# A change to a kernel

A Trainium2 kernel in raw Bass. Each change is traced through the code before it is run; then its result is given, and at the end why.

## The inputs

From the reference program:

~~~python
D_MODEL = 2048
BATCH = 1
SEQ = 256
DEPTH = 1
D_MIX = D_MODEL
D_A = D_MIX // 4
D_B = D_MIX // 4
D_C = D_MIX // 4
D_D = D_MIX // 4
GDN_HEAD_DIM = 128
GDN_HEADS = D_A // GDN_HEAD_DIM
GDN_CONV = 4
GDN_CHUNK = 64
GDN_CHUNK_LOG2 = 6
LRU_BLOCKS = 8
LRU_BLOCK_DIM = D_B // LRU_BLOCKS
LRU_CONV = 4
LRU_C = 8.0
SGU_GROUPS = 4
SGU_GROUP_DIM = D_C // SGU_GROUPS
SGU_CHUNK = 128
SCONV_WIDTH = 3
D_FF = (D_MODEL * 11) // 4
FFN_CONV = 3
IN_SIZES = (D_A, D_A, D_A, D_A, GDN_HEADS, GDN_HEADS, D_B, D_B, 2 * D_C, D_D, D_D, D_D)
N_IN = 4 * D_A + 2 * GDN_HEADS + 2 * D_B + 2 * D_C + 3 * D_D
EPS = 1e-6
HEAD_DIM = 128
ROPE_DIM = HEAD_DIM // 4
ROPE_THETA = 500000.0
BLK = 128
RMS_EPS = 1e-6
DIL_GROUPS = ((128, 1), (512, 4), (2048, 16))
N_DIL_GROUPS = len(DIL_GROUPS)
DIL_HEADS = 4
DIL_WIDTH = N_DIL_GROUPS * DIL_HEADS * HEAD_DIM
DIL_OUT = DIL_HEADS * HEAD_DIM
DIFF_HEADS = 4
DIFF_QK = DIFF_HEADS * 2 * HEAD_DIM
DIFF_OUT = DIFF_HEADS * 2 * HEAD_DIM
D_FF_2 = 5632
def setup_inputs(seed=0):
    out = dict(first_inputs(seed))
    for name, value in second_inputs(seed + 1).items():
        if name != "x":
            out[name + "_2"] = value
    return out
def setup_inputs(seed=0):
    import zlib
    import numpy as np
    out = dict(_drawn_inputs(seed))
    spreads = {}
    factors = {'lru_ba': 8.0,
     'lru_bx': 8.0,
     'sgu_ln_b': 8.0,
     'ffn_conv_b': 6.243,
     'ffn1_norm_2': 8.0,
     'mix_norm_2': 7.817,
     'dil_q_norm_2': 8.0,
     'dil_k_norm_2': 8.0,
     'diff_q_norm_2': 8.0,
     'diff_k_norm_2': 8.0,
     'diff_lk1_2': 8.0,
     'diff_lk2_2': 3.39,
     'diff_subln_2': 8.0,
     'ffn2_norm_2': 8.0}
    for name, (base, spread) in spreads.items():
        noise = np.random.default_rng([zlib.crc32(name.encode()), seed]).standard_normal(out[name].shape)
        drawn = base * np.exp(spread * noise) if base else spread * noise
        out[name] = jnp.asarray(drawn.astype(out[name].dtype))
    for name, factor in factors.items():
        out[name] = (out[name] * factor).astype(out[name].dtype)
    return out
~~~

## The kernel

This version passes the check below. Parts that the changes do not touch are left out, as marked.

~~~python
from contextlib import ExitStack
import numpy as np
import concourse.bass as bass
from concourse import mybir
F32 = mybir.dt.float32
F32R = mybir.dt.float32r
I32 = mybir.dt.int32
ALU = mybir.AluOpType
ACT = mybir.ActivationFunctionType
AX = mybir.AxisListType.X
P = 128
S = 256
DM = 2048
KT = DM // P
EPS = 1e-6
KG = 8
SLOTS = 4
HEADS = 4
FF_TILES = 5632 // P
PAD = 4
# ... lines 21 to 33 left out
CONSTS = {}
# ... lines 35 to 37 left out
    CONSTS[_name] = (_at, _n)
# ... lines 39 to 51 left out
class Product:
    def __init__(self, bodies, tiles, source, first=None, parts=None, woven=False):
        self.bodies, self.tiles, self.source = bodies, tiles, source
        self.first, self.parts = first or [0] * len(tiles), parts
        self.chunks = [(t, k0, min(KG, nk - k0)) for t, nk in enumerate(tiles) for k0 in range(0, nk, KG)]
        self.woven = woven
        self.per_body = len(self.chunks)
        assert not woven or tiles == [2 * KG, 2 * KG]
        assert self.per_body % SLOTS == 0 and len(tiles) % 2 == 0
        self.chunk0 = self.tile0 = self.scaled0 = None
    def place(self, core, scaled=False, unscaled=0):
        self.chunk0, self.tile0, self.scaled0 = core.chunk, core.tile, core.scaled - unscaled
        core.chunk += self.bodies * self.per_body
        core.tile += self.bodies * len(self.tiles)
        if scaled:
            core.scaled += self.bodies * len(self.tiles) - unscaled
        return self
    def of_body(self, i):
        if self.woven and isinstance(i, int) and i == 0:
            return sorted(self.chunks, key=lambda c: (c[1], c[0]))
        return self.chunks
    def of_tile(self, t, i=None):
        return [(u, c) for u, c in enumerate(self.of_body(i)) if c[0] == t]
    def taken_at(self, i):
        if self.woven and isinstance(i, int) and i == 0:
            return {1: 0, 3: 1}
        return {self.of_tile(t)[-1][0]: t for t in range(len(self.tiles))}
# ... lines 79 to 83 left out
        self.flat, self.at = flat, 0
# ... lines 85 to 93 left out
class Core:
    def __init__(self, nc, ctx, d):
# ... lines 96 to 114 left out
        self.vec = self.sb("vectors", [P, N_VECTORS], F32)
        self.const = self.sb("constants", [P, N_CONSTS], F32)
        self.scratch = self.sb("stage_scratch", [P, SCRATCH], F32)
        self.acc = self.scale_bank = None
        self.first_loaded, self.rest_loaded = self.sem("first_loaded"), self.sem("rest_loaded")
        self.loaded = [self.sem(f"weights_loaded{s}") for s in range(SLOTS)]
        self.x_loaded = [self.sem(f"x_loaded{g}") for g in range(KT // 4)]
# ... lines 122 to 124 left out
        self.acc_free = self.sem("acc_free")
        self.cross_ready = self.sem("cross_ready")
        self.z_free = self.sem("z_free")
# ... lines 128 to 146 left out
        self.parts = 0
# ... lines 148 to 171 left out
    def v(self, name, j=0, n=1):
        c = VECTORS[name][0] + j
        return self.vec[:, c:c + n] if isinstance(c, int) else self.vec[:, bass.ds(c, n)]
    def c(self, name):
        c, n = CONSTS[name]
        return self.const[:, c:c + n]
def load_chunk(core, sp, prod, i, u):
    t, k0, nk = prod.of_body(i)[u]
    n = i * prod.per_body + (prod.chunk0 + u)
# ... lines 181 to 189 stand in the diff
    with sp.Fori(0, prod.bodies - ahead) as i:
        for u in range(2 * SLOTS, per + 2 * SLOTS):
            load_chunk(core, sp, prod, i + u // per, u % per)
    for u in range((prod.bodies - ahead) * per + 2 * SLOTS, prod.bodies * per + 2 * SLOTS):
        if u < prod.bodies * per:
            load_chunk(core, sp, prod, u // per, u % per)
        elif following is not None:
            v = u - prod.bodies * per
            load_chunk(core, sp, following, v // following.per_body, v % following.per_body)
def split_high(core, act, n, slot, nk):
    act.wait_ge(core.loaded[slot], n[0])
    act.wait_ge(core.slots_free, n[1] + 1)
    core.nc.scalar.activation(core.high[:, slot, 0:nk, :].rearrange("p a b -> p (a b)"),
                              core.raw[:, slot, 0:nk * P], ACT.Copy).then_inc(core.high_ready, 1)
def split_low(core, dve, n, slot, nk):
    dve.wait_ge(core.high_ready, n[1] + 1)
    core.nc.vector.tensor_tensor(core.low[:, slot, 0:nk, :].rearrange("p a b -> p (a b)"),
                                 core.raw[:, slot, 0:nk * P],
                                 core.high[:, slot, 0:nk, :].rearrange("p a b -> p (a b)").bitcast(F32),
                                 ALU.subtract).then_inc(core.low_ready, 1)
def steps(core, eng, prod, split, lo=0, hi=None, following=None, hold=False):
    hi = prod.bodies if hi is None else hi
    per = prod.per_body
    def body(i, final):
        taken_at = prod.taken_at(i)
        for u in range(per):
# ... lines 216 to 219 left out
            if source is not None and not (hold and final and u == per - 1):
                nk = source.chunks[v % per if source is prod else v - per][2]
# ... lines 222 to 224 left out
    last = hi - 1 if ends else hi
# ... lines 226 to 235 left out
def multiply(core, pe, prod, acc, i, t, before=None, beside=None):
# ... lines 237 to 250 left out
    for u, (_, k0, nk) in own:
        pe.wait_ge(core.low_ready, i * prod.per_body + (prod.chunk0 + u + 1))
        for pair in range(0, nk, 2):
# ... lines 254 to 257 left out
def multiply_pair(core, prod, acc, t, u, pair, k0, before):
    _, _, nk = next(c for c in prod.chunks if c[0] == t and c[1] == k0)
    parts = core.h if prod.parts is None else prod.parts
# ... lines 261 to 267 left out
        core.last = core.nc.tensor.matmul(acc[:, t % 2, 0, :], core.low[:, u % SLOTS, k, :],
                                          parts[:, prod.first[t] + k0 + k, 0, :],
                                          start=False, stop=(k0 + k == prod.tiles[t] - 1))
def pe_steps(core, pe, prod, acc, lo=0, hi=None, before=None):
# ... lines 272 to 293 left out
def multiply_all(core, pe, prod, acc, before=None):
    for _ in pe_steps(core, pe, prod, acc, before=before):
        pass
def beside_product(core, eng, prod, split, following, take, beside):
    per = prod.per_body
    for i in range(prod.bodies):
        for t in range(len(prod.tiles)):
            own = prod.of_tile(t)
            for j, (u, _) in enumerate(own):
# ... lines 303 to 306 left out
                nk = source.chunks[v % per if source is prod else v - per][2]
# ... lines 308 to 312 left out
def take_cross(core, act, prod, acc, i, t):
    last = prod.of_tile(t, i)[-1][0]
    act.wait_ge(core.slots_free, i * prod.per_body + (SLOTS + prod.chunk0 + last + 1))
# ... lines 316 to 329 left out
def with_previous(core, eng, prod, split, following, hold=False):
# ... lines 331 to 334 left out
def square_tile(core, act, src, base, i, n, t):
    act.wait_ge(core.squares_used, i * n + (base + t + 1))
    core.carry_wait(act)
    core.nc.scalar.activation(core.sq[:, t % 2, :], src, ACT.Square).then_inc(core.squared, 1)
def add_squares(core, pool, prod, base, all_but_last=False):
# ... lines 340 to 356 left out
class TokenScale:
    def __init__(self, core, sum_):
        self.core, self.sum, self.norm = core, sum_, core.norms
# ... lines 360 to 372 left out
        self.base, self.tiles = base, tiles
        self.sum_done = (self.core.squares_used, base + KT + 2)
        return self
    def sum_total(self, pe):
        core = self.core
        pe.wait_ge(core.squares_used, self.squares + 2)
        core.nc.tensor.matmul(self.sum, core.c("ones"), core.total[:, :], start=True, stop=True).then_inc(core.summed, 1)
    def sum_total_and_last(self, pe):
        core = self.core
        pe.wait_ge(core.squares_used, self.squares + 1)
        core.nc.tensor.matmul(self.sum, core.c("ones"), core.total[:, :], start=True, stop=False)
        pe.wait_ge(core.squared, self.squares)
        core.nc.tensor.matmul(self.sum, core.c("ones"), core.sq[:, 1, :], start=False, stop=True).then_inc(core.squares_used, 1)
    def sum_tile(self, pe, k):
        core = self.core
        pe.wait_ge(core.squared, self.base + k + 1)
        core.nc.tensor.matmul(self.sum, core.c("ones"), self.tiles[:, k, :], start=(k == 0),
                              stop=(k == KT - 1)).then_inc(core.squares_used, 1)
# ... lines 391 to 395 left out
        core = self.core
# ... lines 397 to 399 left out
        core = self.core
# ... lines 401 to 422 left out
        self.core, self.sources, self.base = core, sources, core.parts
# ... lines 424 to 432 left out
class Normed:
    def __init__(self, core, gain, how, y=None, y_gain=None, squares=None):
        self.core, self.gain, self.how, self.y, self.y_gain, self.x_squares = core, gain, how, y, y_gain, squares
# ... lines 436 to 438 left out
        if how == "prepared":
# ... lines 440 to 442 left out
        self.base, self.xs, self.ys = core.parts, core.xs, core.ys
        self.parts = core.parts - KT
    def passed(self):
        core = self.core
        if self.how != "prepared":
            core.parts += KT
            core.squares += KT
        if self.how == "residual":
# ... lines 451 to 454 left out
    def act(self, act):
        core = self.core
        if self.how == "residual":
            self.y_scale.root(act)
# ... lines 459 to 466 stand in the diff
                high_part(core, act, k, core.x[:, k, :], self.g(k))
                if self.how == "loaded" and k // 4 % 2:
# ... lines 469 to 477 stand in the diff
            eng.wait_ge(core.squared, self.scale.base + k)
            core.carry_wait(eng)
        op(self.x_squares[:, k, :], core.x[:, k, :]).then_inc(core.squared, 1)
    def dve(self, dve):
        core = self.core
        if self.how == "loaded":
            for k in range(KT):
                dve.wait_ge(core.x_loaded[k // 4], 16)
# ... lines 486 to 488 left out
                if k == 7:
                    split_low(core, dve, (16, 1), 1, KG)
            for u in range(2, SLOTS):
                split_low(core, dve, (16, u), u, KG)
        elif self.how == "residual":
# ... lines 494 to 509 left out
    def on(self, pe):
        if self.how == "prepared":
            return lambda t, k: pe.wait_ge(self.core.part_low, self.parts + k + 1) if t == 0 else None
# ... lines 513 to 520 left out
def plain_product_stage(core, prod, operand, out, following, first=None):
# ... lines 522 to 553 left out
        add_squares(core, pool, prod, base, all_but_last=True)
# ... lines 555 to 613 left out
def product_add_stage(core, prod, factor, following, next_gain=None, first=None, x_in=None):
    nc = core.nc
    n = len(prod.tiles)
    squares, xs, parts = core.squares, core.xs, core.parts
# ... lines 618 to 659 left out
def conv_ffn_up_stage(core, prod, operand_of, g_parts, following):
# ... lines 661 to 665 left out
    conv, gelu, g = tail[:, 0:2, :], tail[:, 2, :], tail[:, 3, :]
# ... lines 667 to 680 left out
    def scalar(act):
# ... lines 682 to 685 left out
        def activate(i):
            act.wait_ge(conv_ready, i * 2 + 3)
            nc.scalar.activation(gelu, conv[:, 0, :], ACT.Gelu_apprx_tanh).then_inc(core.activated, 1)
# ... lines 689 to 711 left out
    def vector(dve):
        def convolve(i, t):
            dve.wait_ge(biased_ready, i * 2 + (t + 1))
            nc.vector.scalar_tensor_tensor(conv[:, t, :], hidden[:, t, PAD - 1:PAD - 1 + S], tap(i, t, 1),
                                           conv[:, t, :], ALU.mult, ALU.add).then_inc(own, 1)
            dve.wait_ge(own, i * 2 + (t + 1))
            nc.vector.scalar_tensor_tensor(conv[:, t, :], hidden[:, t, PAD - 2:PAD - 2 + S], tap(i, t, 0),
                                           conv[:, t, :], ALU.mult, ALU.add).then_inc(conv_ready, 1)
        def gated(i):
            dve.wait_ge(core.activated, i + (base + 1))
            dve.wait_ge(conv_ready, i * 2 + 4)
            nc.vector.tensor_tensor(g, gelu, conv[:, 1, :], ALU.mult).then_inc(core.product_ready, 1)
# ... lines 724 to 828 left out
                operand.after_first(pe)
    operand.passed()
    core.pairs += prod.bodies
    return Programs(sync=sync, gpsimd=gpsimd, scalar=scalar, vector=vector, tensor=tensor)
# ... lines 833 to 841 stand in the diff
            load_chunk(core, sp, first, u // first.per_body, u % first.per_body)
    def tensor(pe):
# ... lines 844 to 854 stand in the diff
        dve.sem_inc(core.acc_free, 2)
        split_low(core, dve, (16, 0), 0, first.chunks[0][2])
        dve.wait_ge(core.first_loaded, 32)
    def gpsimd(pool):
# ... lines 859 to 862 left out
Q, K_, V, LRU_X, LRU_G, SGU_V, SGU_U, SC_C, SC_H, SC_B, Z = (4 * j for j in range(11))
PROJ_TILES = 44
PROJ_ORDER = [*range(0, 12), *range(16, 24), *range(28, 32), *range(24, 28), *range(36, 44), *range(32, 36), *range(12, 16)]
MIXED = (LRU_X, SGU_U, SC_C, Z)
UNITS = HEADS * HALVES
HD = 128
CHUNK = 64
# ... lines 870 to 878 left out
    def at(self, n):
        while self.n < n:
            self.n += 1
            yield
class Mixers:
    def __init__(self, core, prod, proj, parts):
        self.core, self.nc, self.prod, self.proj = core, core.nc, prod, proj
        self.parts, self.base = parts, core.parts + KT
# ... lines 887 to 894 left out
        (self.diag, self.gate_sums, self.cols_out, self.ecols, self.masked, self.pool_done, self.scored, self.kk_used,
         self.n_ready, self.transposed, self.weighed, self.taken, self.p_ready, self.pp_done, self.ppt_done,
         self.pt_ready, self.tt_done, self.tt_ready, self.w_done, self.w_out, self.ws_done, self.vn_ready,
         self.o_done, self.st_done, self.o_out, self.state_ready) = (
            core.sem(f"delta_{s}") for s in
                ("diag", "gate_sums", "cols_out", "ecols", "masked", "pool_done", "scored", "kk_used",
                 "n_ready", "transposed", "weighed", "taken", "p_ready", "pp_done", "ppt_done", "pt_ready",
                 "tt_done", "tt_ready", "w_done", "w_out", "ws_done", "vn_ready", "o_done", "st_done",
                 "o_out", "state_ready"))
        (self.centred, self.channel_sums, self.gelu_done, self.lru_acted, self.lru_args, self.lru_gates,
         self.mixed, self.out_done, self.rx_done, self.sc_done, self.sc_own, self.sg_done, self.sq_done,
         self.stat_ready, self.stat_root, self.sv_out, self.v_ready, self.z_mixed) = (
            core.sem(f"mix_{s}") for s in
                ("centred", "channel_sums", "gelu_done", "lru_acted", "lru_args", "lru_gates",
                 "mixed", "out_done", "rx_done", "sc_done", "sc_own", "sg_done", "sq_done", "stat_ready",
                 "stat_root", "sv_out", "v_ready", "z_mixed"))
        flat = core.arena[:, :, :].rearrange("p k s -> p (k s)")
        first = Region(flat[:, 0:LRU_X * (PAD + S)])
        kbg, kg, vb = (first.take(UNITS, P) for _ in range(3))
        rest = Region(flat[:, PROJ_TILES * (PAD + S):])
        self.conv, self.rows = rest.take(16, S), rest.take(8 + 512)
        egrow, decay, attnT, TT, pt0, pw0 = (rest.take(UNITS, P) for _ in range(6))
        self.lru_r = rest.take(4, S)
        parts_at = core.arena_at + 4 * (PROJ_TILES * (PAD + S) + rest.at)
        parts_at += -parts_at % 32
        assert parts_at + 16 * 2 * 2 * HEADS * 4 <= core.arena_at + ARENA_TILES * S * 4
        self.ba_parts = core.nc.alloc_sbuf_tensor_at("ba_halves", [P, KT, 2, 2 * HEADS], F32R, offset=parts_at)
# ... lines 922 to 928 stand in the diff
        self.w_ba = Region(core.scratch[:, 264:392]).take(KT, 2 * HEADS)
        self.state = Region(core.scratch[:, 392:904]).take(HEADS, HD)
        self.lru_i = core.sb("lru_i", [P, 4, S], F32)
        self.lru_w = core.sb("lru_w", [P, 2, 4, P], F32)
# ... lines 933 to 936 left out
        self.beta_e = core.sb("beta_e", [P, HALVES, HEADS], F32)
        self.exp_a = core.sb("exp_a", [P, HEADS], F32)
        self.scales = core.sb("ba_scales", [P, HALVES], F32)
        self.ba2 = core.sb("ba_products", [P, HALVES, 4 * HEADS], F32)
        self.ba = core.sb("ba", [P, HALVES, 2 * HEADS], F32)
        self.cols = core.sb("delta_cols", [P, 6, UNITS], F32)
        self.ends = core.sb("delta_ends", [P, UNITS, 2], F32)
        self.g, self.beta = (core.sb(f"small_{n}", [P, HEADS, HALVES], F32) for n in ("g", "beta"))
        self.lru_c = core.sb("small_lru_c", [P, 4], F32)
        self.var, self.tmp, self.root = core.sq[:, 0, :], core.sq[:, 1, :], core.total[:, :]
        self.pa, self.pb, self.pn = core.wide[0], core.wide[1], core.scale_bank
# ... lines 948 to 952 left out
    def tiles(self, at, n=4):
        return self.proj[:, at:at + n, PAD:PAD + S]
# ... lines 955 to 967 left out
    def sync(self, sp):
        core = self.core
        sp.dma_start(self.w_ba[:, :, :], core.d["w_ba"]).then_inc(self.ba_in, 16)
        sp.dma_start(self.rows[:, 0:HEADS], core.d["a_log"].partition_broadcast(P)).then_inc(self.rows_in, 16)
        sp.dma_start(self.rows[:, HEADS:2 * HEADS], core.d["dt_bias"].partition_broadcast(P)).then_inc(self.rows_in, 16)
        sp.dma_start(self.rows[:, 8:8 + 512], core.d["sgu_b"].partition_broadcast(P)).then_inc(self.rows_in, 16)
# ... lines 974 to 980 left out
    def tensor(self, pe, h_scale, dots_taken):
        nc, core, s = self.nc, self.core, Slots()
        pa, pb, pm, pn = self.pa, self.pb, self.pm, self.pn
        pw, pt, TT = self.pw, self.pt, self.TT
        qT, kT, vT = self.qT, self.kT, self.vT
        def delta(n):
            half, r = n // 2, n % 2
            return half, slice(CHUNK * r, CHUNK * r + CHUNK)
        def powers(it):
# ... lines 990 to 994 left out
            for u in range(UNITS):
                last = nc.tensor.matmul(pa[:, u, :], pt[old][:, u, :], pw[old][:, u, :], start=True, stop=True)
            last.then_inc(self.pp_done, 1)
            if it < ITER - 1:
                for u in range(UNITS):
                    last = nc.tensor.matmul(pb[:, u, :], pw[old][:, u, :], pt[old][:, u, :], start=True, stop=True)
                last.then_inc(self.ppt_done, 1)
        def times_power(it):
            pe.wait_ge(self.p_ready, it + 2)
            for u in range(UNITS):
                last = nc.tensor.matmul(pa[:, u, :], pw[1 - it % 2][:, u, :], TT[:, u, :], start=True, stop=True)
            last.then_inc(self.tt_done, 1)
        def state_part(n):
# ... lines 1008 to 1014 stand in the diff
            half, rows = delta(n)
# ... lines 1016 to 1029 stand in the diff
            for j in range(4):
                last = nc.tensor.matmul((pm, pn)[j // 2][:, j % 2, :], self.lru_w[:, m, j, :], self.conv[:, 12 + j, :],
                                        start=True, stop=True)
            last.then_inc(self.rx_done, 1)
        def channel_sum(out, src):
            for j in range(4):
                last = nc.tensor.matmul(out, core.c("ones"), src[:, j, :], start=(j == 0), stop=(j == 3))
            return last
        def head_squares(i):
            pe.wait_ge(self.squared, i + 1)
            at = slice(4 * (i % 2), 4 * (i % 2) + 4)
            nc.tensor.matmul((pa, pb)[i // 2][:, at, :], core.c("ones"), (self.q_sq, self.k_sq)[i // 2][:, at, :],
# ... lines 1042 to 1045 left out
        for half in range(HALVES):
            last = nc.tensor.matmul(self.p_rs[:, half:half + 1], core.rs[:, half * P:(half + 1) * P], core.c("ident")[:, 0:1],
# ... lines 1048 to 1050 left out
        for turn in range(8):
            yield from s.at(11 + turn)
            half, at = turn // 4, slice(turn // 4 * P, (turn // 4 + 1) * P)
            for k in range(4 * (turn % 4), 4 * (turn % 4) + 4):
                nc.tensor.matmul(self.p_ba[:, half, :], core.h[:, k, 0, at], self.ba_parts[:, k, :, :].rearrange("p a g -> p (a g)"),
                                 start=(k == 0), stop=False)
                last = nc.tensor.matmul(self.p_ba[:, half, 0:2 * HEADS], core.h[:, k, 1, at], self.ba_parts[:, k, 0, :],
# ... lines 1058 to 1062 left out
            yield from s.at(4 * i + 11)
            head_squares(i)
        yield from s.at(34)
        pe.wait_ge(self.gates_ready, 3)
        g8 = self.g[:, :, :].rearrange("p h a -> p (h a)")
# ... lines 1068 to 1074 stand in the diff
                at = slice(4 * g, 4 * g + 4)
                last = nc.tensor.matmul(out[:, at, :], core.c("ones"), rhs[:, at, :], start=True, stop=True)
            last.then_inc(self.gate_sums, 1)
        yield from s.at(38)
        pe.wait_ge(self.normed, 2)
        pe.wait_ge(self.masked, 1)
        pe.wait_ge(self.ecols, 3)
# ... lines 1082 to 1093 stand in the diff
        last.then_inc(self.transposed, 1)
        yield from s.at(42)
        pe.wait_ge(self.n_ready, 2)
        for u in range(UNITS):
            last = nc.tensor.transpose(pa[:, u, :], kT[:, u, :], core.c("ident"))
        last.then_inc(self.transposed, 1)
        for it in range(ITER):
# ... lines 1101 to 1105 left out
            if it == ITER - 1:
                pe.wait_ge(self.silu_done, 5)
                for u in range(UNITS):
                    last = nc.tensor.transpose(pb[:, u, :], vT[:, u, :], core.c("ident"))
# ... lines 1110 to 1114 left out
        for u in range(UNITS):
            last = nc.tensor.matmul(pa[:, u, :], self.kbg[:, u, :], TT[:, u, :], start=True, stop=True)
        last.then_inc(self.w_done, 1)
# ... lines 1118 to 1123 left out
        for u in range(UNITS):
            last = nc.tensor.matmul(pb[:, u, :], TT[:, u, :], self.vb[:, u, :], start=True, stop=True)
        last.then_inc(self.w_done, 1)
        yield from s.at(56)
        pe.wait_ge(self.w_out, 1)
        state_part(0)
        pe.wait_ge(self.lru_gates, 4)
# ... lines 1131 to 1137 stand in the diff
        yield from s.at(58)
        state_part(1)
        yield from s.at(59)
        outputs(1)
        yield from s.at(60)
        state_part(2)
        pe.wait_ge(self.sq_done, 1)
# ... lines 1145 to 1149 left out
        yield from s.at(63)
        outputs(3)
        yield from s.at(65)
        pe.wait_ge(self.squared, 5)
        for g in range(2):
# ... lines 1155 to 1161 stand in the diff
            for half in range(HALVES):
# ... lines 1163 to 1169 stand in the diff
        yield from s.at(68)
        pe.wait_ge(self.w_ready, 1)
        pe.wait_ge(self.sv_out, 2)
        for g in range(4):
            for half in range(HALVES):
                last = nc.tensor.matmul((pm, pn)[g // 2][:, g % 2, half * P:(half + 1) * P],
                                        self.lru_i[:, g, half * P:(half + 1) * P], self.sgu_w[:, g, :], start=True, stop=True)
# ... lines 1177 to 1179 left out
        pe.wait_ge(self.sq_done, 3)
# ... lines 1181 to 1183 left out
        pe.wait_ge(self.sq_done, 4)
        channel_sum(self.p_stat[:, 0, :], self.lru_i).then_inc(self.channel_sums, 1)
    def scalar(self, act):
        nc, core, s = self.nc, self.core, Slots()
        pa, pb, pm, pn = self.pa, self.pb, self.pm, self.pn
        conv, cols = self.conv, self.cols
        gcol, tot, ecol, kgs, bec, left = (cols[:, j, :] for j in range(6))
        beta8 = self.beta[:, :, :].rearrange("p h a -> p (h a)")
        def next_power(it):
            act.wait_ge(self.pp_done, it + 1)
            nc.scalar.activation(self.pw[1 - it % 2], pa[:, :, :], ACT.Copy).then_inc(self.p_ready, 1)
        def take_o(n):
            act.wait_ge(self.o_done, n + 1)
            nc.scalar.activation(self.oT.rearrange("p (h a) c -> p h (a c)", a=HALVES)[:, :, n * CHUNK:(n + 1) * CHUNK],
                                 pb[:, 0:HEADS, 0:CHUNK], ACT.Copy).then_inc(self.o_out, 1)
# ... lines 1199 to 1209 left out
        for i in range(4):
# ... lines 1211 to 1213 left out
            nc.scalar.activation(conv[:, at, :], conv[:, at, :], ACT.Silu).then_inc(self.silu_done, 1)
            yield from s.at(4 * i + 9)
            act.wait_ge(self.silu_done, i + 1)
            nc.scalar.activation(sq, self.by_unit(conv[:, at, :]), ACT.Square).then_inc(self.squared, 1)
# ... lines 1218 to 1227 left out
        nc.scalar.activation(self.beta_e[:, :, :], self.ba[:, :, 0:HEADS], ACT.Exp, scale=-1.0).then_inc(self.gate_exp, 1)
        nc.scalar.activation(self.exp_a[:, :], self.rows[:, 0:HEADS], ACT.Exp).then_inc(self.gate_exp, 1)
# ... lines 1230 to 1234 left out
        nc.scalar.activation(self.egrow, pa[:, :, :], ACT.Exp).then_inc(self.ecols, 1)
        nc.scalar.activation(self.decay, self.decay, ACT.Exp).then_inc(self.ecols, 1)
        yield from s.at(41)
        act.wait_ge(self.transposed, 1)
        nc.scalar.activation(self.pw[0], pb[:, :, :], ACT.Copy).then_inc(self.p_ready, 1)
# ... lines 1240 to 1246 left out
        act.wait_ge(self.pool_done, 2)
# ... lines 1248 to 1254 left out
        nc.scalar.activation(conv[:, 8:12, :], conv[:, 8:12, :], ACT.Silu).then_inc(self.silu_done, 1)
# ... lines 1256 to 1267 left out
        act.wait_ge(self.w_done, 1)
        nc.scalar.activation(self.wT, pa[:, :, :], ACT.Copy).then_inc(self.w_out, 1)
# ... lines 1270 to 1279 left out
        nc.scalar.activation(self.tiles(LRU_X), self.lru_r, ACT.Exp).then_inc(self.lru_acted, 1)
        nc.scalar.activation(self.lru_r, self.lru_r, ACT.Tanh).then_inc(self.lru_acted, 1)
        act.wait_ge(self.centred, 1)
        nc.scalar.activation(self.spare4, self.tiles(SGU_V), ACT.Square).then_inc(self.sq_done, 1)
# ... lines 1284 to 1290 left out
        take_o(3)
        yield from s.at(64)
        act.wait_ge(self.o_out, S // CHUNK)
        nc.scalar.activation(self.o_squares, self.oT, ACT.Square).then_inc(self.squared, 1)
# ... lines 1295 to 1305 stand in the diff
        act.wait_ge(self.out_done, 2)
        nc.scalar.activation(self.lru_r, self.tiles(SGU_U), ACT.Square).then_inc(self.sq_done, 1)
        yield from s.at(73)
        for k in range(4):
# ... lines 1310 to 1319 left out
        act.wait_ge(self.out_done, 3)
        nc.scalar.activation(self.lru_i[:, :, :], self.tiles(SC_C), ACT.Square).then_inc(self.sq_done, 1)
# ... lines 1322 to 1329 left out
    def part_high(self, act, k):
# ... lines 1331 to 1334 left out
        self.nc.scalar.activation(self.parts[:, k, 0, :], self.sources[k], ACT.Copy).then_inc(self.core.part_high, 1)
# ... lines 1336 to 1345 left out
    def vector(self, dve):
        nc, core, s = self.nc, self.core, Slots()
        pa, pb, pm, pn = self.pa, self.pb, self.pm, self.pn
        conv, cols, proj = self.conv, self.cols, self.proj
# ... lines 1350 to 1377 left out
        def next_pt(it):
            dve.wait_ge(self.ppt_done, it + 1)
            nc.vector.tensor_copy(pt[1 - it % 2], pb[:, :, :]).then_inc(self.pt_ready, 1)
        def add_power(it):
            dve.wait_ge(self.tt_done, it + 1)
            dve.wait_ge(self.tt_ready, it + 1)
            nc.vector.tensor_tensor(TT, pa[:, :, :], TT, ALU.add).then_inc(self.tt_ready, 1)
        def new_values(n):
            half, r = n // 2, n % 2
# ... lines 1387 to 1393 stand in the diff
            dve.wait_ge(self.st_done, n + 1)
            for h in range(HEADS):
                last = nc.vector.scalar_tensor_tensor(self.state[:, h, :], self.state[:, h, :],
                                                      self.ends[:, 2 * h + half, r:r + 1], pa[:, HEADS + h, :],
# ... lines 1398 to 1431 left out
        nc.vector.tensor_scalar(self.q_var, pa[:, :, :], EPS, None, ALU.add).then_inc(self.var_ready, 1)
# ... lines 1433 to 1435 left out
        for half in range(HALVES):
# ... lines 1437 to 1449 left out
        nc.vector.tensor_scalar(self.k_var, pb[:, :, :], EPS, None, ALU.add).then_inc(self.var_ready, 1)
# ... lines 1451 to 1470 left out
        nc.vector.scalar_tensor_tensor(
            self.g[:, :, :].rearrange("p h a -> p a h"), sp_in[:, 0:8].rearrange("p (a h) -> p a h", a=HALVES),
            -1.0, self.exp_a[:, :].unsqueeze(1).to_broadcast([P, HALVES, HEADS]), ALU.mult, ALU.mult).then_inc(self.gates_ready, 1)
# ... lines 1474 to 1491 left out
        nc.vector.memset(self.state[:, :, :], 0.0).then_inc(self.state_ready, 1)
# ... lines 1493 to 1506 left out
        nc.vector.tensor_tensor(TT, self.decay, over_units(core.c("causal64")), ALU.mult).then_inc(self.masked, 1)
        nc.vector.tensor_copy(self.ends[:, :, :], self.egrow.rearrange("p u (r c) -> p u r c", r=2)[:, :, :, CHUNK - 1]).then_inc(self.masked, 1)
        yield from s.at(39)
        dve.wait_ge(self.scored, 1)
        dve.wait_ge(self.pool_done, 1)
        nc.vector.tensor_tensor(pt[0], pa[:, :, :], pt[0], ALU.mult).then_inc(self.kk_used, 1)
# ... lines 1513 to 1515 left out
        nc.vector.tensor_tensor(pt[0], pb[:, :, :], pt[0], ALU.mult).then_inc(self.n_ready, 1)
# ... lines 1517 to 1519 left out
        nc.vector.tensor_tensor(self.attnT, pa[:, :, :], TT, ALU.mult).then_inc(self.n_ready, 1)
# ... lines 1521 to 1525 left out
        nc.vector.tensor_tensor(self.kg, pa[:, :, :], each_column(kgs), ALU.mult).then_inc(self.taken, 1)
        self.body_in(dve, LRU_X + 3)
        for it in range(ITER):
# ... lines 1529 to 1541 left out
        dve.wait_ge(self.w_done, 2)
        nc.vector.tensor_copy(self.u_sb, pb[:, :, :]).then_inc(self.taken, 1)
# ... lines 1544 to 1593 left out
        nc.vector.tensor_tensor(a, t, self.tiles(LRU_G), ALU.mult).then_inc(self.out_done, 1)
# ... lines 1595 to 1607 left out
        nc.vector.tensor_tensor(gelu_u, gelu_v, gelu_u, ALU.mult).then_inc(self.out_done, 1)
# ... lines 1609 to 1622 left out
        dve.wait_ge(self.vn_ready, S // CHUNK)
        dve.wait_ge(self.summed, 5)
        nc.vector.tensor_scalar(self.o_mean, pa[:, :, :], 1.0 / HD, EPS, ALU.mult, ALU.add).then_inc(self.var_ready, 1)
        for step in range(3):
# ... lines 1627 to 1630 left out
            if step == 1:
# ... lines 1632 to 1634 left out
                nc.vector.tensor_tensor(held, held, self.tiles(SC_B), ALU.mult).then_inc(self.out_done, 1)
        yield from s.at(82)
        own.settle()
        nc.vector.scalar_tensor_tensor(self.o_n, self.oT, core.v("gdn_norm"), self.o_n, ALU.mult, ALU.mult).then_inc(self.normed, 1)
# ... lines 1639 to 1648 left out
    def gpsimd(self, pool):
        nc, core, s = self.nc, self.core, Slots()
# ... lines 1651 to 1663 left out
            steps.add(nc.gpsimd.tensor_tensor(out[:, at:at + 2, :], out[:, at:at + 2, :], tap[:, at:at + 2, :], ALU.add))
        yield from s.at(18)
        pool.wait_ge(self.ecols, 4)
        nc.gpsimd.tensor_tensor(self.pt[0], self.decay, core.c("neg_strict64").unsqueeze(1).to_broadcast([P, UNITS, P]),
                                ALU.mult).then_inc(self.pool_done, 1)
# ... lines 1669 to 1674 stand in the diff
        weigh(0, 0)
        yield from s.at(34)
        weigh(0, 1)
        add_tap(0)
# ... lines 1679 to 1692 left out
        self.core, self.mixers = core, mixers
# ... lines 1694 to 1718 left out
class Rotary:
    def __init__(self, core, memory):
        self.core, self.nc = core, core.nc
# ... lines 1722 to 1731 left out
        nc, core, ang, turns, trig = self.nc, self.core, self.ang, self.turns, self.core.trig
# ... lines 1733 to 1750 left out
    def dot(self, pe):
        pe.wait_ge(self.dot_in, 2)
        self.nc.tensor.matmul(self.p_dot, self.core.c("ones"), self.dots, start=True, stop=True).then_inc(self.dot_done, 1)
# ... lines 1754 to 1759 left out
        nc, core, trig, lam, exps = self.nc, self.core, self.core.trig, self.core.lam, self.exps
# ... lines 1761 to 1766 left out
class Attention:
    SCALE = HD ** -0.5
    UNITS = [(False, h, a) for h in range(HEADS) for a in range(HALVES)] + \
            [(True, h, a) for h in range(HEADS) for a in range(HALVES)]
    def __init__(self, core, proj, lam, memory):
        self.core, self.nc, self.proj, self.lam = core, core.nc, proj, lam
# ... lines 1773 to 1818 left out
    def weigh_values(self, pe, n):
        diff, h, a = self.UNITS[n]
        pe.wait_ge(self.pt_out, n + 1)
        if n:
            pe.wait_ge(self.out_done, n)
# ... lines 1824 to 1833 left out
            last = self.nc.tensor.matmul(self.p_s[:, h, :], self.core.c("ones"), self.proj[:, DV + h, :],
                                         start=True, stop=True)
# ... lines 1836 to 1854 left out
        at = (slice(None), slice(0, self.mats(diff)), slice(0, a + 1), slice(None))
# ... lines 1856 to 1858 left out
    def take_out(self, act, n):
# ... lines 1860 to 1863 left out
        self.nc.scalar.activation(self.proj[:, t:t + ne, a * P:(a + 1) * P], self.p_o[:, 0:ne, :],
                                  ACT.Copy).then_inc(self.out_done, 1)
    def square_heads(self, act):
        act.wait_ge(self.out_done, len(self.UNITS))
        for e in range(2):
            heads = self.proj[:, FQ:FQ + 8, :].rearrange("p (h e) s -> p h e s", e=2)[:, :, e, :]
            self.nc.scalar.activation(self.proj[:, DV + 4 * e:DV + 4 * e + 4, :], heads, ACT.Square).then_inc(self.sq_ready, 1)
# ... lines 1871 to 1920 left out
class Branches:
    N = 12
    def __init__(self, core, proj, attention, parts):
        self.core, self.attention, self.parts, self.base = core, attention, parts, core.parts
        self.sources = [proj[:, t, :] for t in (*range(DQ, DQ + 4), *range(FK, FK + 8))]
        core.parts += self.N
    def high(self, act, ks):
        for k in ks:
# ... lines 1929 to 1932 left out
            self.core.nc.scalar.activation(self.parts[:, k, 0, :], self.sources[k], ACT.Copy).then_inc(self.core.part_high, 1)
# ... lines 1934 to 1943 left out
def mix_in_stage(core, prod, operand_of, proj, trig, lam, branch_parts, following):
# ... lines 1945 to 1961 left out
    UNITS, LAST_V, DIL_UNITS = len(attention.UNITS), QK_BODIES + V_BODIES, HEADS * HALVES
# ... lines 1963 to 1965 left out
    def pair(m):
# ... lines 1967 to 1971 left out
    def scalar(act):
# ... lines 1973 to 1981 left out
        def head_step(i, t):
            if t == 0:
                taken(core, act, prod, i - 1, 1)
                nc.scalar.activation(sq, pair(i - 1), ACT.Square).then_inc(squared, 1)
# ... lines 1986 to 2123 left out
    def tensor(pe):
# ... lines 2125 to 2128 left out
        for i, t in pe_steps(core, pe, prod, acc, 1, 1 + QK_BODIES):
            if t == 0:
                pe.wait_ge(squared, i)
                nc.tensor.matmul(p_sq[:, :, :], core.c("ones"), sq, start=True, stop=True).then_inc(summed, 1)
# ... lines 2133 to 2215 left out
def constants():
    t = np.arange(P)
    same = t[:, None] // CHUNK == t[None, :] // CHUNK
    parts = {
        "ident": np.eye(P), "ones": np.ones((P, P)),
# ... lines 2221 to 2225 left out
    return np.concatenate([np.asarray(parts[n], np.float32) for n in CONSTS], axis=1)
# ... lines 2227 to 2229 left out
    seen = [(dist >= 0) & (dist <= window) & (dist % dilation == 0) for window, dilation in DILATIONS] + [dist >= 0]
    return np.where(np.stack(seen, axis=2), 0.0, MASKED).astype(np.float32)
def whole(nc, d, out):
    def tiles_of(name, tile):
        def source(i, t, k0, nk):
            return d[name][tile(i, t)][:, k0:k0 + nk, :].rearrange("p a b -> p (a b)")
        return source
    def pair(i, t):
        return 2 * i + t
# ... lines 2239 to 2246 stand in the diff
            return Product(FF_TILES, [KT, KT], source, woven=woven)
        def branch_source(i, t, k0, nk):
            name = ("w_dil_branch_2", "w_diff_branch_2")[t % 2]
            return d[name][2 * i + t // 2][:, k0:k0 + nk, :].rearrange("p a b -> p (a b)")
# ... lines 2251 to 2257 stand in the diff
        p_down1 = proj_product("ffn1_w_down_2", KT, FF_TILES, g_parts).place(core)
        p_in2 = proj_product("w_in_2", MIX_TILES).place(core, scaled=True, unscaled=DV)
        branch_parts = core.over(core.arena_at + 4 * S * 4, "branch_halves", Branches.N)
        p_branch = Product(KT // 2, [4, 8, 4, 8], branch_source, first=[0, 4, 0, 4], parts=branch_parts).place(core)
        p_out2 = proj_product("w_out_2", KT, parts=y_parts).place(core)
        p_up2 = gate_up_product(2).place(core, scaled=True)
        p_down2 = proj_product("ffn2_w_down_2", KT, FF_TILES, g_parts).place(core)
# ... lines 2265 to 2270 left out
        mixers = Mixers(core, p_in, proj, mixed_parts)
        w_in = w_in_stage(core, p_in, mixers, lambda i, t: proj[:, 2 * i + t, PAD:PAD + S], p_out, proj[:, :, 0:PAD])
        w_out = plain_product_stage(core, p_out, Mixed(core, mixers), lambda i, t: core.arena[:, 2 * i + t, :], p_up)
# ... lines 2274 to 2361 left out
def kernel(**inputs):
# ... lines 2363 to 2380 left out
    arrays["w_out"] = weight_tiles(np.roll(a["w_out"][0], -512, axis=0))
    vectors = {
# ... lines 2383 to 2405 left out
~~~

## The check

Each version is built for the chip and then run in the instruction-level simulator with its race detector on. The run must end, and the outputs must be finite and agree with the reference within bounds. A version can fail by a data race, a semaphore race, a deadlock, NaN or inf, wrong values, a read of memory that it has not written, or a refusal by the build. The simulator fills memory that was never written with NaN and refuses most reads of bytes that still belong to an earlier tile. The race detector takes semaphore waits and drains, with what follows from them, as order. Queue order serves between TensorE's matmuls and transposes, except in the row-tile case below; on another engine it does not order a compute instruction's write after an earlier compute instruction's read, whatever the distance. It also counts as data races, when nothing orders them, two engines on one PSUM bank and 32-partition quadrant, reads included; two matmuls from different row tiles of one tiling mode into one bank and quadrant; and two Pool instructions in which different Q7 cores both read or both write the same 16 partitions, the cores being counted from each operand's start partition. A wait on an engine's compute instruction covers its earlier compute instructions. Most reads of SBUF or PSUM bytes last written under another tensor's name are refused, padding included.

## Change 1, to the kernel above

~~~diff
--- before.py
+++ after.py
@@ -181,9 +181,6 @@
     if not (isinstance(n, int) and n < SLOTS):
         sp.wait_ge(core.low_ready, n - (SLOTS - 1))
     sp.dma_start(core.raw[:, u % SLOTS, 0:nk * P], prod.source(i, t, k0, nk)).then_inc(core.loaded[u % SLOTS], 16)
-def prefetch(core, sp, prod):
-    for u in range(SLOTS):
-        load_chunk(core, sp, prod, 0, u)
 def stream(core, sp, prod, following):
     per = prod.per_body
     ahead = -(-2 * SLOTS // per)
@@ -459,8 +456,8 @@
         if self.how != "prepared":
             for k in range(KT):
                 if self.how == "loaded":
-                    if k == 4:
-                        split_high(core, act, (16, 1), 1, KG)
+                    if k in (4, 8, 12):
+                        split_high(core, act, (16, k // 4), k // 4, KG)
                     act.wait_ge(core.x_loaded[k // 4], 16)
                 if self.how == "residual":
                     act.wait_ge(core.x_ready, self.xs + k + 1)
@@ -469,9 +466,6 @@
                     self.square(act, k, lambda sq, x: core.nc.scalar.activation(sq, x, ACT.Square))
                 if self.how == "residual":
                     core.nc.scalar.activation(self.x_squares[:, k, :], core.x[:, k, :], ACT.Square).then_inc(core.squared, 1)
-            if self.how == "loaded":
-                for u in range(2, SLOTS):
-                    split_high(core, act, (16, u), u, KG)
     def square(self, eng, k, op):
         core = self.core
         if k and k % 4 == 0:
@@ -833,9 +827,15 @@
 def start_stage(core, first):
     nc = core.nc
     def sync(sp):
-        prefetch(core, sp, first)
+        ones, rest = CONSTS["ones"][0], CONSTS["ones"][0] + P
+        sp.dma_start(core.vec[:, 0:16], core.d["vectors"][:, 0:16]).then_inc(core.first_loaded, 16)
+        sp.dma_start(core.const[:, ones:rest], core.d["consts"][:, ones:rest]).then_inc(core.first_loaded, 16)
+        for chunks, groups in (((0,), (0,)), ((1,), (1, 2)), ((2,), (3,)), ((3,), ())):
+            for u in chunks:
+                load_chunk(core, sp, first, 0, u)
+            for g in groups:
+                sp.dma_start(core.x[:, 4 * g:4 * g + 4, :], core.d["x"][:, 4 * g:4 * g + 4, :]).then_inc(core.x_loaded[g], 16)
         sp.dma_start(core.vec[:, 16:], core.d["vectors"][:, 16:]).then_inc(core.rest_loaded, 16)
-        ones, rest = CONSTS["ones"][0], CONSTS["ones"][0] + P
         sp.dma_start(core.const[:, 0:ones], core.d["consts"][:, 0:ones]).then_inc(core.rest_loaded, 16)
         sp.dma_start(core.const[:, rest:], core.d["consts"][:, rest:]).then_inc(core.rest_loaded, 16)
         for u in range(SLOTS, 2 * SLOTS):
@@ -844,11 +844,6 @@
         pe.sem_inc(core.slots_free, SLOTS)
         pe.wait_ge(core.first_loaded, 32)
     def scalar(act):
-        ones = slice(CONSTS["ones"][0], CONSTS["ones"][0] + P)
-        act.dma_start(core.vec[:, 0:16], core.d["vectors"][:, 0:16]).then_inc(core.first_loaded, 16)
-        act.dma_start(core.const[:, ones], core.d["consts"][:, ones]).then_inc(core.first_loaded, 16)
-        for g in range(KT // 4):
-            act.dma_start(core.x[:, 4 * g:4 * g + 4, :], core.d["x"][:, 4 * g:4 * g + 4, :]).then_inc(core.x_loaded[g], 16)
         split_high(core, act, (16, 0), 0, first.chunks[0][2])
         act.wait_ge(core.first_loaded, 32)
     def vector(dve):
@@ -922,7 +917,8 @@
         self.g_diag, self.b_diag, self.kbg, self.kg, self.vb = kbg, kg, kbg, kg, vb
         self.egrow, self.decay, self.attnT, self.TT = egrow, decay, attnT, TT
         self.pw, self.pt = (pw0, egrow), (pt0, decay)
-        self.wT, self.u_sb, self.v_new, self.oT = pw0, pt0, kbg, decay
+        self.wT, self.u_sb, self.oT = pw0, pt0, decay
+        self.v_new = kbg[:, 0:HEADS, :], kbg[:, HEADS:2 * HEADS, :]
         self.o_squares, self.o_mean, self.o_n, self.o_tmp = egrow, TT, pw0, pt0
         self.q_sq, self.k_sq, self.q_var, self.k_var, self.l2_tmp = egrow, decay, attnT, TT, pt0
         self.rotary_memory = pw0.rearrange("p u c -> p (u c)")
@@ -1008,7 +1004,7 @@
             half, rows = delta(n)
             pe.wait_ge(self.state_ready, n + 1)
             for h in range(HEADS):
-                last = nc.tensor.matmul(pa[rows, h, :], self.wT[:, 2 * h + half, rows], self.state[:, h, :],
+                last = nc.tensor.matmul(pa[:, h, :], self.wT[:, 2 * h + half, :], self.state[:, h, :],
                                         start=True, stop=True)
             last.then_inc(self.ws_done, 1)
         def outputs(n):
@@ -1016,14 +1012,15 @@
             pe.wait_ge(self.vn_ready, n + 1)
             if n:
                 pe.wait_ge(self.o_out, n)
+            v_new = self.v_new[n % 2]
             for h in range(HEADS):
                 nc.tensor.matmul(pb[:, h, 0:CHUNK], self.state[:, h, :], qT[:, 2 * h + half, rows], start=True, stop=False)
-                last = nc.tensor.matmul(pb[:, h, 0:CHUNK], self.v_new[rows, h, :], self.attnT[rows, 2 * h + half, rows],
+                last = nc.tensor.matmul(pb[:, h, 0:CHUNK], v_new[:, h, :], self.attnT[:, 2 * h + half, rows],
                                         start=False, stop=True)
             last.then_inc(self.o_done, 1)
             if n < S // CHUNK - 1:
                 for h in range(HEADS):
-                    last = nc.tensor.matmul(pa[:, HEADS + h, :], self.kg[rows, 2 * h + half, :], self.v_new[rows, h, :],
+                    last = nc.tensor.matmul(pa[:, HEADS + h, :], self.kg[:, 2 * h + half, :], v_new[:, h, :],
                                             start=True, stop=True)
                 last.then_inc(self.st_done, 1)
         def lru_gate(m):
@@ -1068,7 +1065,7 @@
         nc.tensor.matmul(self.p_cols[:, 0:UNITS], core.c("causal64"), g8, start=True, stop=True)
         nc.tensor.matmul(self.p_cols[:, UNITS:2 * UNITS], core.c("block64"), g8, start=True, stop=True).then_inc(self.gate_sums, 1)
         for n, (out, rhs) in enumerate(((pa, self.g_diag), (pb, self.b_diag))):
-            yield from s.at(35 + n)
+            yield from s.at(36 + n)
             pe.wait_ge(self.var_ready, n + 1)
             pe.wait_ge(self.diag, n + 1)
             for g in range(2):
@@ -1082,12 +1079,11 @@
         for u in range(UNITS):
             last = nc.tensor.matmul(pa[:, u, :], kT[:, u, :], kT[:, u, :], start=True, stop=True)
         last.then_inc(self.scored, 1)
-        yield from s.at(40)
+        yield from s.at(41)
         pe.wait_ge(self.kk_used, 1)
         for u in range(UNITS):
             last = nc.tensor.matmul(pa[:, u, :], kT[:, u, :], qT[:, u, :], start=True, stop=True)
         last.then_inc(self.scored, 1)
-        yield from s.at(41)
         pe.wait_ge(self.n_ready, 1)
         for u in range(UNITS):
             last = nc.tensor.transpose(pb[:, u, :], pt[0][:, u, :], core.c("ident"))
@@ -1131,7 +1127,6 @@
         lru_gate(1)
         yield from s.at(57)
         pe.wait_ge(self.taken, 2)
-        pe.wait_ge(self.pool_done, 2)
         outputs(0)
         pe.wait_ge(self.gelu_done, 2)
         channel_sum(self.p_stat[:, 0, :], self.tiles(SGU_V)).then_inc(self.channel_sums, 1)
@@ -1155,7 +1150,7 @@
             at = slice(4 * g, 4 * g + 4)
             last = nc.tensor.matmul(pa[:, at, :], core.c("ones"), self.o_squares[:, at, :], start=True, stop=True)
         last.then_inc(self.summed, 1)
-        yield from s.at(66)
+        yield from s.at(67)
         pe.wait_ge(self.lru_gates, 8)
         pe.wait_ge(self.v_ready, 1)
         for g in range(4):
@@ -1163,7 +1158,6 @@
                 last = nc.tensor.transpose((pm, pn)[g // 2][:, g % 2, half * P:(half + 1) * P],
                                            self.proj[:, SGU_V + g, PAD + half * P:PAD + (half + 1) * P], core.c("ident"))
         last.then_inc(self.transposed, 1)
-        yield from s.at(67)
         pe.wait_ge(self.stat_ready, 1)
         pe.wait_ge(self.sq_done, 2)
         channel_sum(self.p_stat[:, 0, :], self.conv[:, 12:16, :]).then_inc(self.channel_sums, 1)
@@ -1295,11 +1289,12 @@
         self.body_in(act, SGU_U + 3)
         nc.scalar.activation(self.tiles(SGU_U), self.tiles(SGU_U), ACT.Gelu_apprx_tanh).then_inc(self.gelu_done, 1)
         yield from s.at(66)
+        act.wait_ge(self.out_done, 1)
+        nc.scalar.activation(conv[:, 12:16, :], self.tiles(LRU_X), ACT.Square).then_inc(self.sq_done, 1)
+        yield from s.at(67)
         act.wait_ge(self.transposed, 4)
         for j, bank in enumerate((pm, pn)):
             nc.scalar.activation(self.lru_i[:, 2 * j:2 * j + 2, :], bank[:, :, :], ACT.Copy).then_inc(self.sv_out, 1)
-        act.wait_ge(self.out_done, 1)
-        nc.scalar.activation(conv[:, 12:16, :], self.tiles(LRU_X), ACT.Square).then_inc(self.sq_done, 1)
         yield from s.at(69)
         stat_root(2)
         yield from s.at(71)
@@ -1387,7 +1382,9 @@
             rows = slice(CHUNK * r, CHUNK * r + CHUNK)
             u_by = self.u_sb.rearrange("p (h a) d -> p h a d", a=HALVES)
             dve.wait_ge(self.ws_done, n + 1)
-            nc.vector.tensor_tensor(self.v_new[rows, 0:HEADS, :], u_by[rows, :, half, :], pa[rows, 0:HEADS, :],
+            if n == 0:
+                dve.wait_ge(self.pool_done, 3)
+            nc.vector.tensor_tensor(self.v_new[r][rows, :, :], u_by[rows, :, half, :], pa[rows, 0:HEADS, :],
                                     ALU.subtract).then_inc(self.vn_ready, 1)
         def next_state(n):
             half, r = n // 2, n % 2
@@ -1669,6 +1666,9 @@
         yield from s.at(20)
         pool.wait_ge(self.scored, 2)
         nc.gpsimd.tensor_tensor(self.qT, self.qT, self.egrow, ALU.mult).then_inc(self.pool_done, 1)
+        yield from s.at(27)
+        pool.wait_ge(self.w_done, 1)
+        nc.gpsimd.memset(self.kbg[:, :, :], 0.0).then_inc(self.pool_done, 1)
         yield from s.at(33)
         pool.wait_ge(self.channel_sums, 2)
         held_times(0)
@@ -2239,8 +2239,8 @@
     with ExitStack() as ctx:
         core = Core(nc, ctx, d)
         stored, x_back, y_low = (core.sem(n) for n in ("stored", "x_back", "y_low"))
-        def proj_product(name, tiles, nk=KT, parts=None):
-            return Product(tiles // 2, [nk, nk], tiles_of(name, pair), parts=parts)
+        def proj_product(name, tiles, nk=KT, parts=None, woven=False):
+            return Product(tiles // 2, [nk, nk], tiles_of(name, pair), parts=parts, woven=woven)
         def gate_up_product(n, woven=False):
             def source(i, t, k0, nk):
                 return d[f"ffn{n}_w_{('gate', 'up')[t]}_2"][i][:, k0:k0 + nk, :].rearrange("p a b -> p (a b)")
@@ -2251,7 +2251,7 @@
         g_parts, y_parts = core.g_parts, core.y_parts
         p_in = proj_product("w_in", PROJ_TILES).place(core, scaled=True)
         mixed_parts = core.over(core.arena_at + 4 * PROJ_TILES * (PAD + S), "mixed_halves", KT)
-        p_out = proj_product("w_out", KT, parts=mixed_parts).place(core)
+        p_out = proj_product("w_out", KT, parts=mixed_parts, woven=True).place(core)
         p_up = Product(FF_TILES, [KT, KT], tiles_of("ffn_up", lambda i, t: i + FF_TILES * t), woven=True).place(core, scaled=True)
         p_down = proj_product("ffn_down", KT, FF_TILES, g_parts).place(core)
         p_up1 = gate_up_product(1, woven=True).place(core, scaled=True)
~~~

### Trace

1. Hunks in diff order.
 - `prefetch` is deleted.
 - `Normed.act` splits weight slots 1, 2, 3 at `k in (4, 8, 12)`; the later loop over slots 2 and 3 goes.
 - `start_stage`: all first DMAs (vec, ones, chunks 0-3, x groups 0-3) move to SP; ACT issues none.
 - `v_new` becomes two halves of `kbg`, units 0-3 and 4-7.
 - `state_part` writes `pa[:, h, :]`; `outputs` contracts over 128 partitions.
 - PE slots 35+n become 36+n, 40 joins 41, 66 joins 67.
 - PE drops its `pool_done` 2 wait at slot 57.
 - ACT moves the LRU square (`sq_done` 2) ahead of the `sv_out` copies.
 - `new_values` waits `pool_done` 3 at n = 0.
 - Pool gains a memset of `kbg` after `w_done` 1.
 - `p_out` becomes woven.

2. Start-up loads. `load_chunk(core, sp, first, 0, u)` has n = 0..3, an integer below SLOTS, so SP waits on nothing. SP issues vec, ones, chunk 0, x0, chunk 1, x1, x2, chunk 2, x3, chunk 3. `first_loaded` gets 16 + 16 and is waited at 32, the full count of both; each `x_loaded[g]` and each `loaded[u]` gets one DMA of 16. The Trainium skill says only the full 16 means all data landed, and every printed wait here uses a full count. `ones, rest` is now bound before its first use. The printed caller of `prefetch` is gone; any other caller would stand in unprinted lines.

3. Could ACT hang in its loop? At k = 4 it waits `loaded[1]` ≥ 16 and `slots_free` ≥ 2, at k = 8 slot 2 and ≥ 3, at k = 12 slot 3 and ≥ 4. PE opens with `pe.sem_inc(core.slots_free, SLOTS)`, so 4 is there. `high_ready` still rises in the order slot 0, 1, 2, 3. DVE's `split_low` of slot 1 at k = 7 needs `high_ready` 2, produced at ACT's k = 4; slots 2 and 3 follow DVE's loop. ACT now makes them earlier, so no cycle forms in the printed waits.

4. Who fills `v_new` before PE reads 128 rows? `kbg` has UNITS = 8 matrices, so 0:4 and 4:8 fit. Pool's `memset(self.kbg[:, :, :], 0.0)` zeros all of it, then DVE writes `v_new[r][rows]`: rows 0-63 of half 0 for n = 0, 2 and rows 64-127 of half 1 for n = 1, 3. The complementary rows stay zero, because no printed write touches them. The bytes keep the name under which `kbg` is viewed.

5. Is the memset ordered after the last use of `kbg`? The matmul `self.kbg[:, u, :], TT` ends in `last.then_inc(self.w_done, 1)`, the first increment, and Pool waits `w_done` 1. After it, DVE at n = 0 waits `pool_done` 3. The printed Pool increments are the `neg_strict64` product (1), the `qT` product (2) and the memset (3), matching existing waits for 1 and 2. PE's `vn_ready` wait inherits this order. Both sides hold.

6. With PE's `pool_done` 2 wait gone, is `qT` still finished before `outputs(0)`? The chain is Pool increment 3, DVE wait, `vn_ready` 1, PE. A count of 3 includes the `qT` increment, so the removed wait is replaced by a stronger one.

7. Reuse of the halves. `new_values(2)` overwrites half 0, read by `outputs(0)`. DVE first waits `ws_done` 3, posted by `state_part(2)` at PE slot 60, later than `outputs(0)` at 57 and `outputs(1)` at 59. A wait on an engine's compute instruction covers its earlier compute instructions. The same holds for n = 3 with half 1.

8. Full-height `pa`. `pa[:, h, :]` for h 0-3 is 4 × 128 fp32 = 2 KiB, one bank; `HEADS + h` is the other. `state_part(n)` now also touches the quadrants DVE read for n - 1. It waits `state_ready` n + 1, which for n > 0 follows DVE's state update; that update needs `st_done`, from PE work gated by `vn_ready`, so DVE's earlier bank read is done. For n = 0, `w_out` 1 orders ACT's read of `pa`. DVE reads only `rows`, so the additional output rows are discarded. The old 64-row operands at partition 64 become full-array ones, which removes row tiles rather than adding any.

9. Could unused rows bring NaN times zero? `attnT` is `pa * TT` with `TT = decay * causal64`, written over all 128 partitions. Off-block elements would be NaN only if `decay` were infinite there, yet `pt[0] = decay * neg_strict64` has the same `decay` and is transposed and contracted over all 128 partitions in `powers`; an infinity would already spoil the passing version. `kg` is written whole, `pa * each_column(kgs)`. Zero rows then contribute exactly zero, so values agree.

10. Accumulation bits. In `outputs`, each head's start matmul clears bits over its bank, and its partner accumulates before the next head starts. The next start does not alter data of finished heads.

11. Slot moves. `Slots.at` only advances: 34, 36, 37, 38, 41, 42 is monotone. At 41 PE posts `scored` 2 before waiting `n_ready` 1, while DVE prints the `n_ready` 1 product before the `attnT` product; no cycle. Consumers' slots are partly left out; a one-slot delay sits against weight splits running SLOTS ahead.

12. ACT at 66 now waits `out_done` 1 before `sv_out`. Does `out_done` 1 need `sv_out`? It is DVE's LRU product `a, t, LRU_G`; the printed consumer of `sv_out` is PE at 68. `conv[:, 12:16]` was read by `lru_gate`, whose results feed that LRU product, so the overwrite has its order. `sq_done` still counts SGU_V, LRU, SGU_U, SC_C.

13. Does Pool's wait on `w_done` 1 block work PE needs first? The hunk shows Pool's slots 20, 27, 33 adjacent, with slot 33 waiting `channel_sums` 2, later in PE order than `w_done`. PE reaches `w_done` 1 without anything printed after the memset. Stage work between Pool slots is left out.

14. Woven `p_out`. Tiles are [16, 16], equal to `[2 * KG, 2 * KG]`; per_body is 4, divisible by SLOTS. Body 0 goes (0,0), (1,0), (0,8), (1,8), all of 8 matrices, so the splits' `nk` is unchanged. `load_chunk` uses `of_body(i)` with integer 0, because the preceding stage loads chunks 0-7. `taken_at` gives {1: 0, 3: 1}; at step 1 a take of tile 0 needs chunk 2, already split with four slots ahead. `take_cross` asks `of_tile(t, i)`, giving 2. The bodies of `pe_steps`, `Mixed.on` and `plain_product_stage` are left out, though `p_up` drives `Product` woven with the same shape.

15. Forecast: a pass. The riskiest new access is PE's 128-row read of `v_new`, closed by the memset and `dve.wait_ge(self.pool_done, 3)`. The remaining doubt is the woven order through the unprinted stage, where a hang or a race would show first.

Verdict before the run: it passes the check (chance of passing: 80 in 100).

### Result

The version passed the check. It also gave the right result on a Trainium2 chip.

## Why change 1 passed

A near version failed with a data race:

~~~text
RaceCondition: Serialization hazard (Pool instruction with Q7 core 4 writing SBUF partitions 64-79 then Pool instruction with Q7 core 0 writing SBUF partitions 64-79): the earlier instruction is Pool instruction #37 and engine Pool is only synchronized with Pool instructions through #35 when the current instruction issues; two Q7 cores both reading, or both writing, the same 16 SBUF partitions at the same time can corrupt data and hang the Pool engine (seen on trn2 hardware). Make the Pool engine wait for the earlier instruction's completion before it issues the current one.
Earlier instruction:
[cut]
~~~

From that version to this one:

~~~diff
--- before.py
+++ after.py
@@ -1128,5 +1128,4 @@
         yield from s.at(57)
         pe.wait_ge(self.taken, 2)
-        pe.wait_ge(self.pool_done, 4)
         outputs(0)
         pe.wait_ge(self.gelu_done, 2)
@@ -1384,4 +1383,6 @@
             u_by = self.u_sb.rearrange("p (h a) d -> p h a d", a=HALVES)
             dve.wait_ge(self.ws_done, n + 1)
+            if n == 0:
+                dve.wait_ge(self.pool_done, 3)
             nc.vector.tensor_tensor(self.v_new[r][rows, :, :], u_by[rows, :, half, :], pa[rows, 0:HEADS, :],
                                     ALU.subtract).then_inc(self.vn_ready, 1)
@@ -1668,6 +1669,5 @@
         yield from s.at(27)
         pool.wait_ge(self.w_done, 1)
-        for r in range(2):
-            nc.gpsimd.memset(self.v_new[r][CHUNK * (1 - r):CHUNK * (2 - r), :, :], 0.0).then_inc(self.pool_done, 1)
+        nc.gpsimd.memset(self.kbg[:, :, :], 0.0).then_inc(self.pool_done, 1)
         yield from s.at(33)
         pool.wait_ge(self.channel_sums, 2)
~~~

The easiest place to break was the zeroing of `v_new`. The near version cleared only the complementary rows: at r = 0 its memset started at partition 64. The rule comes from the message, with cores counted from the operand's start partition: there core 0 writes partitions 64-79. The earlier Pool instruction #37 had core 4 on 64-79, as an operand starting at partition 0 gives. The message does not name it by line. It is probably not the `qT` product: ACT waits `pool_done` 2 before the Silu of `conv[:, 8:12, :]`, and PE waits `silu_done` 5 before it posts `w_done` 1, so Pool's wait covers that product. It would then be a Pool instruction in lines left out, such as stage work between the slots. `pool.wait_ge(self.w_done, 1)` did not cover it: Pool was synchronized with itself only through #35.

`nc.gpsimd.memset(self.kbg[:, :, :], 0.0)` starts at partition 0 and spans all 128, so each core keeps to the 16 partitions it has in any other full-height Pool instruction. No additional Pool wait is needed for that.

Clearing everything also clears the rows that DVE fills, so the order moved: DVE's `if n == 0: dve.wait_ge(self.pool_done, 3)` precedes the first write into `v_new`, and PE inherits it through `vn_ready`. With one memset the count is 3, where the near version's PE waited for 4. The kernel before change 1 had no memset there.

The trace in hindsight. The forecast was right. Steps 4 to 6 decided it: the full memset comes after `w_done` 1, DVE waits `pool_done` 3 before filling its rows, and PE follows by `vn_ready`. One slip had no effect: step 1 says that chunks 0-3 move to SP, but `prefetch` already issued them there, and only the vector, ones and x loads moved. The trace did not test the new Pool instruction's start partition against its Pool neighbours; step 13 looked there only for blocking, so the rule that failed the near version went unexamined. Step 14 rested on the left-out bodies of `pe_steps` and `plain_product_stage`, step 13 partly on left-out Pool work, and step 11 on left-out consumer slots. The pass settles the woven `p_out` order and the slot moves for this check, and the correct chip result agrees.

To carry over. When a Pool memset is added on part of the partitions, count its Q7 cores from its start partition and compare them with the unwaited Pool instructions before it. If it is widened to avoid the clash, check that writers of the newly covered rows wait for it.
